# A change to a kernel

A Trainium2 kernel in raw Bass. Each change is traced through the code before it is run; then its result is given, and at the end why.

## The inputs

From the reference program:

~~~python
D_MODEL = 1024
BATCH = 1
SEQ = 1024
DEPTH = 1
DEC_BATCH = 8
DEC_SEQ = 8
PAST_LEN = 1024
PAGE_SIZE = 128
N_HEADS = 8
QK_NOPE = 64
QK_ROPE = 32
V_HEAD = 64
Q_RANK = 384
KV_RANK = 256
MLA_WIDTH = N_HEADS * V_HEAD
QK_SCALE = (QK_NOPE + QK_ROPE) ** -0.5
ROPE_BASE = 10000.0
Q_BLOCK = 128
N_GROUPS = 8
GROUP_DIM = 64
GMLP_WIDTH = N_GROUPS * GROUP_DIM
CHUNK = 128
OFF_KV = Q_RANK
OFF_KR = OFF_KV + KV_RANK
OFF_G = OFF_KR + QK_ROPE
IN_COLS = OFF_G + 2 * GMLP_WIDTH
MIX_WIDTH = MLA_WIDTH + GMLP_WIDTH
D_FF = -(-8 * D_MODEL // (3 * 256)) * 256
EPS = 1e-6
kernel_name = "hymba_mla_gmlp_decoder_step"
_drawn_inputs = setup_inputs
def setup_inputs(seed: int = 0) -> dict:
    key = jax.random.key(seed)
    ks = iter(jax.random.split(key, 32))
    f32 = jnp.float32
    def nrm(shape, scale):
        return jax.random.normal(next(ks), shape, f32) * scale
    def gain(shape):
        return 1.0 + 0.05 * jax.random.normal(next(ks), shape, f32)
    n_pages = PAST_LEN // PAGE_SIZE
    n_used = DEC_BATCH * n_pages
    n_pool = n_used + (n_used + 3) // 4
    page_table = jax.random.permutation(next(ks), n_pool)[:n_used].reshape(DEC_BATCH, n_pages).astype(jnp.int32)
    return {
        "x_prompt": nrm((BATCH, SEQ, D_MODEL), 1.0),
        "x_sample": nrm((DEC_BATCH, DEC_SEQ, D_MODEL), 1.0),
        "cache_ckv": nrm((DEPTH, n_pool, PAGE_SIZE, KV_RANK), 1.0),
        "cache_krope": nrm((DEPTH, n_pool, PAGE_SIZE, QK_ROPE), 1.0),
        "page_table": page_table,
        "norm1_g": gain((DEPTH, D_MODEL)),
        "w_in": nrm((DEPTH, D_MODEL, IN_COLS), D_MODEL ** -0.5),
        "q_norm_g": gain((DEPTH, Q_RANK)),
        "w_q_up": nrm((DEPTH, Q_RANK, N_HEADS * (QK_NOPE + QK_ROPE)), Q_RANK ** -0.5),
        "kv_norm_g": gain((DEPTH, KV_RANK)),
        "w_uk": nrm((DEPTH, KV_RANK, N_HEADS, QK_NOPE), KV_RANK ** -0.5),
        "w_uv": nrm((DEPTH, KV_RANK, N_HEADS, V_HEAD), KV_RANK ** -0.5),
        "v_norm_g": gain((DEPTH, GMLP_WIDTH)),
        "v_norm_b": nrm((DEPTH, GMLP_WIDTH), 0.02),
        "w_spatial": nrm((DEPTH, N_GROUPS, CHUNK, CHUNK), CHUNK ** -0.5),
        "b_spatial": 1.0 + nrm((DEPTH, N_GROUPS, CHUNK), 0.1),
        "out_norm_mla_g": gain((DEPTH, MLA_WIDTH)),
        "out_norm_gmlp_g": gain((DEPTH, GMLP_WIDTH)),
        "w_out": nrm((DEPTH, MIX_WIDTH, D_MODEL), MIX_WIDTH ** -0.5),
        "norm2_g": gain((DEPTH, D_MODEL)),
        "w_gate": nrm((DEPTH, D_MODEL, D_FF), D_MODEL ** -0.5),
        "w_up": nrm((DEPTH, D_MODEL, D_FF), D_MODEL ** -0.5),
        "w_down": nrm((DEPTH, D_FF, D_MODEL), D_FF ** -0.5),
        "final_norm_g": gain((D_MODEL,)),
    }
def setup_inputs(seed=0):
    import zlib
    import numpy as np
    out = dict(_drawn_inputs(seed))
    spreads = {}
    factors = {'v_norm_b': 2.873}
    for name, (base, spread) in spreads.items():
        noise = np.random.default_rng([zlib.crc32(name.encode()), seed]).standard_normal(out[name].shape)
        drawn = base * np.exp(spread * noise) if base else spread * noise
        out[name] = __import__('jax').numpy.asarray(drawn.astype(out[name].dtype))
    for name, factor in factors.items():
        out[name] = (out[name] * factor).astype(out[name].dtype)
    return out
~~~

## The kernel

This version passes the check below. Parts that the changes do not touch are left out, as marked.

~~~python
from contextlib import ExitStack
import concourse.bass as bass
from concourse import mybir
F32 = mybir.dt.float32
F32R = mybir.dt.float32r
I32 = mybir.dt.int32
ALU = mybir.AluOpType
ACT = mybir.ActivationFunctionType
AX = mybir.AxisListType
P = 128
D = 1024
SEQ = 1024
# ... lines 13 to 15 left out
KD = D // P
H = 8
NOPE, ROPE, VH = 64, 32, 64
# ... lines 19 to 53 left out
TURNS = NF // 2
HALF, SUB = T // 2, T // 4
KH = KD // 2
ROWS_OUT = [*range(KH, KD), *range(KH)]
OUT_STEPS = [(i, 2 * (i // KD) + c) for i in range(2 * KD - 2) for c in range(2)]
OUT_STEPS += [(i, c) for c in (2, 3) for i in (2 * KD - 2, 2 * KD - 1)]
ADDED_1, ADDED_2 = KD - 2, 2 * KD - 5
PROD = 7
SUMS = 14
GATE_UP = ((0, 2, 4), (1, 3, 6))
M2, M6, M4, M1, M3, M5, M7 = range(7)
A_TERMS = {M2: ((2, 1), (3, 1)), M6: ((2, 1), (0, -1)), M4: ((3, 1),), M1: ((0, 1), (3, 1)),
           M3: ((0, 1),), M5: ((0, 1), (1, 1)), M7: ((1, 1), (3, -1))}
# ... lines 67 to 75 stand in the diff
PASSES = PROD + 1
COLUMNS = ((HALF, HALF), (0, SUB), (SUB, SUB))
def rows(t):
    return P if t < NT - 1 else NS
def offsets(n):
    return [*range(0, n - P + 1, P)] + ([n - P] if n % P else [])
def tr_count(u):
    return 12 * (u // 2) + 4 * (u % 2)
# ... lines 84 to 92 left out
def build(nc, d):
    ctx = ExitStack()
    with ctx:
# ... lines 96 to 220 left out
        bufP, bufC = reg.put("bufP", [P, 2, HALF]), reg.put("bufC", [P, 2, HALF])
        bufD = Region(C0).put("bufD", [P, 2, HALF])
        reg = Region(B0, C0)
        ab = [reg.put(f"ab{b}", [P, TURNS, HALF]) for b in range(2)]
        reg = Region(A0, B0)
        ab += [reg.put(f"ab{b}", [P, TURNS, HALF]) for b in (2, 3)]
        bHL = [reg.put(f"bHL{r}", [P, 2, HALF], F32R) for r in range(RING)]
        bsum = reg.put("bsum", [P, 2, HALF])
        araw = Region(B0 + 3 * 16 * HALF * 2, C0).put("araw", [P, RING, 2, 512])
        aHL = [Region(S0 + 4096 * r).put(f"aHL{r}", [P, 2, 512], F32R) for r in range(2)]
        aHL += [Region(V0 + 8192 + 4096 * r).put(f"aHL{2 + r}", [P, 2, 512], F32R) for r in range(2)]
        part = Region(V0 + 16384, nc.sbuf_usable_end).put("part", [P, KH, HALF])
        a7, b7 = Region(B0).put("a7", [P, TURNS, 512]), ab[1]
        sqh = Region(A0).put("sqh", [P, KD, HALF])
        reg = Region(A0 + 4 * TURNS * HALF, A0 + 8 * TURNS * HALF)
        aHL += [reg.put(f"aHL{r}", [P, 2, 512], F32R) for r in range(4, 7)]
        sqy = reg.put("sqy", [P, KH, HALF])
        aHL[4:4] = [Region(B0 + 3 * 16 * HALF * 2 + 4096 * r).put(f"aHL{7 + r}", [P, 2, 512], F32R) for r in range(RING)]
# ... lines 239 to 246 left out
        def sem(name):
            return ctx.enter_context(nc.semaphore(name))
        ld_norm1, ld_const, ld_cs, ld_uk, ld_uv = (
            sem(n) for n in ("ld_norm1", "ld_const", "ld_cs", "ld_uk", "ld_uv"))
        ld_x = [sem(f"ld_x{c}") for c in range(len(CH1))]
        raw_full = [sem(f"raw_full{s}") for s in range(2)]
        cp_full = [sem(f"cp_full{s}") for s in range(CB)]
        out_v, out_ckv, out_ky = sem("out_v"), sem("out_ckv"), sem("out_ky")
        made, made_r, made_z, sp_masked, split_seen, split_hi, split_lo = (
            sem(n) for n in ("made", "made_r", "made_z", "sp_masked", "split_seen", "split_hi", "split_lo"))
        nm_sq, nm_sum, nm_pick, nm_column, nm_mean, nm_pow, nm_diag, nm_spread = (
            sem("nm_" + n) for n in ("sq", "sum", "pick", "column", "mean", "pow", "diag", "spread"))
        n1_x, n1_hi, n1_lo = (sem("n1_" + n) for n in ("x", "hi", "lo"))
        v_ready, v_gelu, v_b1, v_b2, v_ve, v_rv, v_n1, v_n2, v_fin, v_hi, v_lo = (
            sem("v_" + n) for n in ("ready", "gelu", "b1", "b2", "ve", "rv", "n1", "n2", "fin", "hi", "lo"))
        sp_ready, sp_free = sem("sp_ready"), sem("sp_free")
        u_ready, u_gelu, u_g, u_sq, u_ve, u_rv, u_gn, u_tr, u_out = (
            sem("u_" + n) for n in ("ready", "gelu", "g", "sq", "ve", "rv", "gn", "tr", "out"))
        z_ready, z_free = sem("z_ready"), sem("z_free")
        kr_a, kr_ok, kr_two, kr_hi, kr_lo = (sem("kr_" + n) for n in ("a", "ok", "two", "hi", "lo"))
        n2_x, n2_hi, n2_lo = (sem("n2_" + n) for n in ("x", "hi", "lo"))
        gen_ready, gen_free, gen_hi = sem("gen_ready"), sem("gen_free"), sem("gen_hi")
        q_nope, q_hi, q_lo, q_s = (sem("q_" + n) for n in ("nope", "hi", "lo", "s"))
        vg_ready, vg_hi, vg_free = sem("vg_ready"), sem("vg_hi"), sem("vg_free")
        s_ready, s_nm, s_exp, s_rc, s_pn, s_pd = (
            sem("s_" + n) for n in ("ready", "nm", "exp", "rc", "pn", "pd"))
        t_ready, t_hi, t_free, pv_x, o_free = (sem(n) for n in ("t_ready", "t_hi", "t_free", "pv_x", "o_free"))
        q4_ready, q4_e = sem("q4_ready"), sem("q4_e")
        s4_ready, s4_mk, s4_nm, s4_exp, s4_rc = (
            sem("s4_" + n) for n in ("ready", "mk", "nm", "exp", "rc"))
        t4_ready, t4_a, t4_b, t4_new, pv4, o4_tok, o4_ready, o4, a4, a4_e = (
            sem(n) for n in ("t4_ready", "t4_a", "t4_b", "t4_new", "pv4", "o4_tok", "o4_ready", "o4", "a4", "a4_e"))
        n3_x = sem("n3_x")
        m_hi, m_lo, w_ready, w_free = sem("m_hi"), sem("m_lo"), sem("w_ready"), sem("w_free")
        n4_sq, n4_added, rs_x = sem("n4_sq"), sem("n4_added"), sem("rs_x")
        x2_out = [sem(f"x2_out{j}") for j in range(2)]
        h2_x, t_x, x_hi, x_lo_d = (sem("x_" + n) for n in ("h2", "t", "hi", "lo_d"))
        ff_full = [sem(f"ff_full{r}") for r in range(RING)]
        s_add, cw_hi, cw_lo, prod = sem("s_add"), sem("cw_hi"), sem("cw_lo"), sem("prod")
# ... lines 286 to 291 stand in the diff
        x2s = nc.dram_tensor("x2s", (P, KD, T), F32).ap()
        acts = nc.dram_tensor("acts", (4, TURNS, P, HALF), F32).ap()
        def z_banks(g, j):
            b = 2 * g + (0 if j in (0, 3, 4, 5) else 4)
            return b
        def pair(b):
            return ps[:, b:b + 2, 0:SUB]
# ... lines 299 to 303 left out
        def raw_loads(t):
            return 16 * (TURNS + sum(LOADS[v // TURNS] for v in range(t % RING, t + 1, RING)))
        def a_made(t):
            return TURNS * A_MADE.index(t // TURNS) + t % TURNS + 1
        def block_tile(b, k):
            n = TURNS * (b - 1) + k
            return ab_full[1 + n % 3], 16 * (n // 3 + 1)
        def weights_of(t):
            k = t % TURNS
            return aHL[t % RING] if t < LAST else aHL[(LAST + k) % RING] if k < RING else aHL[k]
        def highs(t, part):
            return 2 * t + 1 + part if t < LATE else LATE + t + 1
        def lows(t):
            return highs(t, 1)
        def wait_act(engine, b, k):
# ... lines 319 to 329 stand in the diff
                s = p - M7
                return b7[:, k, SUB * s:SUB * s + SUB]
            return bsum[:, b_sum_slot(t), :] if len(B_TERMS[p]) == 2 else ab[B_TERMS[p][0][0]][:, k, :]
        def b_sum_slot(t):
            return (sums_to(B_TERMS, t) - 1) % 2
        def b_sum_before(t):
            n = sums_to(B_TERMS, t)
# ... lines 337 to 339 left out
        def adds_to(p):
            return sum(len(TARGETS[v]) for v in range(p))
        def y_block(b):
            i, j = b // 2, b % 2
            return x2[:, KH * i:KH * i + KH, HALF * j:HALF * j + HALF]
# ... lines 345 to 352 left out
        def _(sp_):
# ... lines 354 to 357 left out
            def load_x(c):
                c0, n = CH1[c]
                sp_.dma_start(x1[:, :, c0:c0 + n], d["x"][:, :, c0:c0 + n]).then_inc(ld_x[c], 16)
# ... lines 361 to 392 left out
            def fetch(b, numbers):
                for j, page in enumerate(numbers):
# ... lines 395 to 420 left out
            def load_rows(j):
                sp_.dma_start(x2[:, 2 * j:2 * j + 2, :], d["x"][:, 2 * j:2 * j + 2, :]).then_inc(ld_x[j], 16)
# ... lines 423 to 435 left out
            def gate_up(i, b):
                src = d["w_gu"][bass.ds(4 * i + b, 1), :, :].rearrange("a p n -> (a p) n")
                sp_.dma_start(wraw[:, b, :], src).then_inc(ff_full[b], 16)
# ... lines 439 to 453 left out
            def store_act(i, b, x):
                dst = acts[b, bass.ds(i, 1), :, :].rearrange("a p n -> (a p) n")
                sp_.dma_start(dst, x).then_inc(act_out[b], 16)
            def turn(i, last=False):
                sp_.wait_ge(s_add, 4 * i + 3)
                sp_.wait_ge(cw_lo, PROD * i + 1)
                if last:
                    load_down(0)
                else:
                    gate_up(i + 1, 0)
                sp_.wait_ge(blocks, 4 * i + 1)
# ... lines 465 to 484 stand in the diff
                sp_.wait_ge(blocks, 4 * i + 3)
                store_act(i, 2, bufC[:, 1, :])
                sp_.wait_ge(blocks, 4 * i + 4)
                store_act(i, 1, bufP[:, 1, :])
            def load_ab0(k0, k1):
# ... lines 490 to 496 stand in the diff
                sp_.wait_ge(act_out[b], 16 * (TURNS if k == TURNS - 1 else TURNS - 1))
                full, count = block_tile(b, k)
                if count > 16:
                    sp_.wait_ge(full, count - 16)
                sp_.dma_start(ab[b][:, k, :], acts[b, k, :, :]).then_inc(full, 16)
            def load_down(t):
                p, k = t // TURNS, t % TURNS
# ... lines 504 to 517 stand in the diff
                    turn(2 * i + (1 + r))
            turn(TURNS - 2)
            turn(TURNS - 1, last=True)
            rows_back = {2 * j + 1 + (0 if m >= KH else TURNS): m for m in range(KD) for j in (m % KH,)}
            for t in range(RING, LAST):
                sp_.wait_ge(dn_lo, 2 * (t - RING) + 1)
                load_down(t)
                n = t - RING
# ... lines 526 to 529 left out
                if n in rows_back:
# ... lines 531 to 533 left out
                    sp_.dma_start(x2[:, m, :], x2s[:, m, :]).then_inc(ld_x[m // 2], 16)
            for h, (c0, n) in enumerate(COLUMNS):
# ... lines 536 to 542 left out
        def _(pool):
            def split(n, hi, lo, width=1024, turns=0, i=0):
# ... lines 545 to 548 left out
                pool.tensor_scalar(hi, r, 1.0, 0.0, ALU.mult, ALU.add).then_inc(split_hi, 1)
                if lo is not None:
                    pool.wait_ge(split_hi, n + 1 + turns * i)
                    pool.tensor_tensor(lo, r, hi, ALU.subtract).then_inc(split_lo, 1)
# ... lines 553 to 556 left out
            def add_squares(i):
# ... lines 558 to 560 left out
                pool.tensor_tensor(sqa[:, :], sqa[:, :], sqb[:, i % 2, :], ALU.add).then_inc(n4_added, 1)
# ... lines 562 to 582 left out
            for t in range(NT + 1):
# ... lines 584 to 595 left out
                if t >= 2:
                    w = t - 2
                    pool.wait_ge(v_hi, w + 1)
                    pool.tensor_tensor(vL[:, w, :], vf[:, w, :], vH[:, w, :], ALU.subtract).then_inc(v_lo, 1)
# ... lines 600 to 628 left out
            def query_lo(p):
                for hh in range(2):
                    for c, (c0, n) in enumerate(CH):
# ... lines 632 to 634 left out
                        pool.tensor_tensor(qL[:, hh, c0:c0 + n], qt_[:, j % 3, 0:n],
                                           qH[:, hh, c0:c0 + n], ALU.subtract).then_inc(q_lo, 1)
# ... lines 637 to 647 left out
            pool.tensor_tensor(kL[NOPE:P, 1, :], kr[NOPE:P, 0:SEQ], kH[NOPE:P, 1, :],
                               ALU.subtract).then_inc(kr_lo, 1)
# ... lines 650 to 681 left out
            def add_quarter(c):
# ... lines 683 to 685 left out
                pool.tensor_tensor(sqa[:, cols], sqa[:, cols], sqb[:, 0, cols], ALU.add).then_inc(n4_added, 1)
            def weights_low(i, j, par):
                pool.wait_ge(cw_hi, PROD * i + j + 1)
                w = ws[(par + j) % 2]
                pool.tensor_tensor(w[:, 1, :], w_source(j), w[:, 0, :], ALU.subtract).then_inc(cw_lo, 1)
# ... lines 691 to 712 left out
        def _(pe):
# ... lines 714 to 723 left out
            def spread(j, bank, n):
                pe.wait_ge(nm_diag, j + 1)
                for i, o in enumerate(offsets(n)):
# ... lines 727 to 810 left out
            for m in range(KQ + KC + 1):
                pe.wait_ge(split_lo, N_IN + m + 1)
                s = m % 2
                for c, (c0, n) in enumerate(CH):
# ... lines 815 to 945 left out
            def sample_scores(g):
# ... lines 947 to 957 left out
                for r in range(KC):
                    for part in range(2):
                        for i in range(2):
                            b = 2 * g + i
                            nc.tensor.matmul(ps[NS * i:NS * i + NS, bank + part, :].rearrange("p (g n) -> p g n", g=4),
                                             qlat[:, r, NS * b:NS * b + NS],
                                             cp[b % CB][:, 4 * part:4 * part + 4, P * r:P * r + P],
                                             start=r == 0, stop=False)
                for part in range(2):
                    for j in range(BLOCKS):
                        n = slice(ROPE * j, ROPE * j + ROPE)
                        for i in range(2):
                            b = 2 * g + i
                            out = ps[NS * i:NS * i + NS, bank + part, :].rearrange("p (g n) -> p g n", g=4)
                            nc.tensor.matmul(out[:, :, n], qz[j // 2][:, j % 2, b, :],
                                             cp[b % CB][:, 4 * part:4 * part + 4, 2 * KVR:REC],
# ... lines 974 to 1053 left out
            def row_sums(g, bank, sources, at):
                for i, o in enumerate(at):
                    for x, src in enumerate(sources):
# ... lines 1057 to 1059 left out
            for q, (i, c) in enumerate(OUT_STEPS):
# ... lines 1061 to 1072 left out
                for j, k in enumerate(MIXED):
# ... lines 1074 to 1083 left out
                elif q == 2 * KD + 2:
                    pe.wait_ge(nm_diag, J_N4 + 1)
                    for x in range(2):
                        for j, o in enumerate(offsets(SUB)):
# ... lines 1088 to 1165 left out
            def token_sums(h, sources, bank, n, gap):
                for x, src in enumerate(sources):
                    for i, o in enumerate(offsets(n)):
# ... lines 1169 to 1171 left out
            def token_spread(h, banks):
                pe.wait_ge(nm_diag, J_N5 + h + 1)
                n = COLUMNS[h][1]
                for x, b in enumerate(banks):
                    for c in range(0, SUB, P):
                        a, z = SUB * x + c, min(SUB * x + c + P, SUB * x + SUB)
                        while a < z:
                            i = next(i for i, o in enumerate(offsets(n)) if o <= a < o + P)
                            o = offsets(n)[i]
                            e = min(z, o + P)
                            last = nc.tensor.matmul(ps[:, b, a - SUB * x:e - SUB * x], ones[:, :],
                                                    diag5[:, i, a - o:e - o], start=True, stop=True)
                            a = e
                last.then_inc(nm_spread, 1)
# ... lines 1186 to 1192 stand in the diff
                    token_spread(0, (5, 7))
                elif t == LATE + 5:
                    pe.wait_ge(n5_add, 9)
                    token_sums(1, [sqt[:, 0, 0, :]], 0, SUB, 0)
                elif t == LATE + 8:
                    token_spread(1, (2,))
                pe.wait_ge(dn_lo, lows(t))
                w, x = weights_of(t), bHL[t % RING]
                for o in range(KH):
                    if p == M7 + 1 and k == 0:
# ... lines 1203 to 1205 left out
                        pe.wait_ge(dn_ev, KH * (p - 1) + o + 1)
                    elif k == 0:
                        pe.wait_ge(added, SUMS * TURNS + o - 3)
                    at = slice(P * o, P * o + P)
                    for s in range(2) if p < M7 else (p - M7,):
                        cols = slice(SUB * s, SUB * s + SUB) if p < M7 else slice(0, SUB)
                        last = mm3(ps[:, 2 * o + s, 0:SUB], w[:, 0, at], w[:, 1, at], x[:, 0, cols], x[:, 1, cols],
# ... lines 1213 to 1219 stand in the diff
                    if o == 0:
                        pe.wait_ge(y_last, KH + i + 1)
                        nc.tensor.matmul(ps[:, 1 + 2 * i, 500:501], sqy[:, 0, SUB + c:SUB + c + P], ones[:, 0:1],
                                         start=True, stop=False)
                    last = nc.tensor.matmul(ps[:, 1 + 2 * i, 500:501], sqt[:, 1, o, c:c + P], ones[:, 0:1],
                                            start=False, stop=o == KH - 1)
            last.then_inc(nm_sum, 1)
# ... lines 1227 to 1229 left out
        def _(act):
# ... lines 1231 to 1234 left out
            def squares1(c):
                c0, n = CH1[c]
                act.wait_ge(ld_x[c], 16)
# ... lines 1238 to 1318 left out
            for c, (c0, n) in enumerate(CH):
# ... lines 1320 to 1365 left out
            def move_weighed(u):
                p, hh, blk = u // 4, u // 2 % 2, u % 2
                act.wait_ge(pv_x, tr_count(u + 1))
                part = slice(VH * hh, VH * hh + VH)
                hi(aT[part, p, 512 * blk:512 * blk + 512], ps[part, 6 + u % 2, :]).then_inc(o_free, 1)
# ... lines 1371 to 1485 left out
            def weights_high(i, j, par):
# ... lines 1487 to 1490 left out
                if j in (0, 1, 5):
                    b = {0: 0, 1: 1, 5: 3}[j]
                    act.wait_ge(ff_full[b], 16 * i + 16)
# ... lines 1494 to 1513 left out
            def silu(i, x, sums):
                act.wait_ge(added, SUMS * i + sums)
                nc.scalar.activation(x, x, ACT.Silu).then_inc(gated, 1)
# ... lines 1517 to 1536 left out
            silu(0, bufC[:, 0, :], 1)
# ... lines 1538 to 1541 left out
            silu(0, bufD[:, 0, :], 7)
            weights_high(1, 0, 1)
            silu(0, bufC[:, 0, :], 11)
            silu(0, bufP[:, 0, :], 13)
            def down_high(t):
                p, k = t // TURNS, t % TURNS
                if t >= LAST + RING:
                    act.wait_ge(dn_lo, 2 * LAST)
                    act.wait_ge(b_sum, sums_to(B_TERMS, LAST + TURNS - 1))
                elif t >= RING:
                    step_done(act, t - RING)
                elif t < 2:
                    act.wait_ge(cw_lo, PROD * (TURNS - 1) + 4)
                    act.wait_ge(s_add, 4 * TURNS)
                else:
                    act.wait_ge(prod, 2 * PROD * TURNS - 2)
# ... lines 1558 to 1564 stand in the diff
                if t < RING:
                    act.wait_ge(prod, 2 * PROD * TURNS - (0 if t else 2))
                elif t >= LAST + RING:
                    step_done(act, t - RING)
                if p >= M7:
                    act.wait_ge(b_sum, sums_to(B_TERMS, LAST + k))
                    x = act_of(t)
                elif len(B_TERMS[p]) == 2:
                    act.wait_ge(b_sum, sums_to(B_TERMS, t))
                    x = act_of(t)
                else:
                    b = B_TERMS[p][0][0]
                    wait_act(act, b, k)
                    x = ab[b][:, k, :]
                hi(bHL[t % RING][:, 0, 0:SUB if p >= M7 else HALF], x).then_inc(dn_hi, 1)
            def step_done(engine, t):
                p, k = t // TURNS, t % TURNS
                if k == TURNS - 1:
                    engine.wait_ge(dn, sums_done(p, KH - 1))
                else:
                    engine.wait_ge(dn, (TURNS - 1 + KH) * p + k + 1)
            def turn(i, par, last=False):
                weights_high(i, 1, par)
                keep_p1(i, 0)
                weights_high(i, 2, par)
                keep_p1(i, 1)
                silu(i, bufC[:, 0, :], 1)
# ... lines 1592 to 1603 stand in the diff
                for r in range(2):
                    turn(2 * i + (1 + r), 1 - r)
            turn(TURNS - 2, 1)
            turn(TURNS - 1, 0, last=True)
            act_high(1)
            def keep_product(p):
                if p == 0:
                    act.wait_ge(act_out[1], 16 * TURNS)
                    act.wait_ge(act_out[3], 16 * TURNS)
                else:
                    act.wait_ge(y_add, adds_to(p))
                for o in range(KH):
                    act.wait_ge(dn, sums_done(p, o))
                    hi(halves(part[:, o, :]), pair(2 * o)).then_inc(dn_ev, 1)
# ... lines 1618 to 1620 left out
            for t in range(2, STEPS):
                if t < LATE:
                    down_high(t)
                act_high(t)
                if t % TURNS == RING - 2 and TURNS <= t < LATE:
                    keep_product(t // TURNS - 1)
                if t == LAST + 1:
                    act.wait_ge(dn_lo, 2 * LAST)
                    act.wait_ge(b_sum, sums_to(B_TERMS, LAST + TURNS - 1))
                    act.wait_ge(y_add, adds_to(M5))
# ... lines 1631 to 1638 stand in the diff
                    for x in range(2):
                        hi(rs5[:, SUB * x:SUB * x + SUB], ps[:, 5 + 2 * x, 0:SUB]).then_inc(rs_x, 1)
                elif t == LATE + 4:
                    act.wait_ge(y_last, KH)
                    square(sqt[:, 0, :, :], slice(0, KH), slice(0, SUB), n5_sq)
            for o in range(KH):
                act.wait_ge(y_last, KH + o + 1)
                square(sqt[:, 1, o, :], o, slice(SUB, HALF), n5_t)
        @block.vector
        def _(dve):
            def scaled(out, x, gain, factor):
                return nc.vector.scalar_tensor_tensor(out, x, gain, factor, ALU.mult, ALU.mult)
            def columns(j, bank, width, n, picked=diag):
# ... lines 1652 to 1665 left out
                nc.vector.tensor_reduce(sums[:, 0:k], picked[:, 0:k, :], AX.X, ALU.add).then_inc(nm_column, 1)
                dve.wait_ge(nm_column, j + 1)
                nc.vector.tensor_scalar(ms[:, j % 4, 0:k], sums[:, 0:k], 1.0 / width, EPS,
                                        ALU.mult, ALU.add).then_inc(nm_mean, 1)
# ... lines 1670 to 1682 left out
            def norm1(c):
# ... lines 1684 to 1686 left out
                for k in range(KD + 1):
# ... lines 1688 to 1690 left out
                    if k:
                        dve.wait_ge(n1_hi, KD * c + k)
                        nc.vector.tensor_tensor(hL[:, k - 1, c0:c0 + n], x1[:, k - 1, c0:c0 + n],
                                                hH[:, k - 1, c0:c0 + n], ALU.subtract).then_inc(n1_lo, 1)
            def weights_lo(n, lo, hi):
                dve.wait_ge(split_hi, n + 1)
                nc.vector.tensor_tensor(lo, raw[:, n % 2, :], hi, ALU.subtract).then_inc(split_lo, 1)
# ... lines 1698 to 1704 left out
            for t in range(NT + 1):
                if t == 2:
                    norm1(3)
                if t < NT:
# ... lines 1709 to 1714 left out
                    nc.vector.tensor_scalar(ve[0:m, t % 4:t % 4 + 1], mv[0:m, s, 1:2], EPS, None,
                                            ALU.add).then_inc(v_ve, 1)
                if t >= 1:
# ... lines 1718 to 1720 left out
                    nc.vector.tensor_scalar(x, x, mv[0:m, w % 2, 0:1], rv[0:m, w % 4:w % 4 + 1], ALU.subtract,
# ... lines 1722 to 1725 left out
                    nc.vector.tensor_tensor(x, x, vgb[0:m, 1, :], ALU.add).then_inc(v_fin, 1)
# ... lines 1727 to 1729 left out
            for g in range(G):
                dve.wait_ge(sp_ready, g + 1)
                nc.vector.tensor_scalar(mix[:, 0:8, GD * g:GD * g + GD],
                                        ps[:, 4 + g % 4, :].rearrange("p (c n) -> p c n", c=8),
                                        bs[:, g:g + 1], None, ALU.add).then_inc(sp_free, 1)
            dve.wait_ge(sp_ready, G + 1)
            grp = "p (g n) -> p g n"
            nc.vector.tensor_tensor(mix[0:NS, 8, :].rearrange(grp, g=G), ps[0:NS, 4, :].rearrange(grp, g=G),
                                    bs8[:, :].unsqueeze(2).broadcast_to((NS, G, GD)), ALU.add).then_inc(sp_free, 1)
            dve.wait_ge(sp_free, G + 1)
            for t in range(NT + 1):
# ... lines 1741 to 1745 left out
                if t >= 1:
# ... lines 1747 to 1749 left out
                    nc.vector.tensor_scalar(ve[0:m, s], ssq[0:m, s], 1.0 / GW, EPS, ALU.mult,
                                            ALU.add).then_inc(u_ve, 1)
# ... lines 1752 to 1765 left out
            def low2(j):
# ... lines 1767 to 1769 left out
                nc.vector.tensor_tensor(lo[:, :, c0:c0 + n], x[:, :, c0:c0 + n], h[:, :, c0:c0 + n],
                                        ALU.subtract).then_inc(n2_lo, 1)
# ... lines 1772 to 1775 left out
            def rope_key(c):
# ... lines 1777 to 1786 left out
                nc.vector.tensor_tensor(kr[NOPE:QK, cols], kr[NOPE:QK, cols], qr2[NOPE:QK, 0:n],
                                        ALU.add).then_inc(kr_ok, 1)
# ... lines 1789 to 1797 left out
            nc.vector.tensor_tensor(kL[NOPE:P, 0, :], kr[NOPE:P, 0:SEQ], kH[NOPE:P, 0, :],
                                    ALU.subtract).then_inc(kr_lo, 1)
            def move_gen(p, i):
# ... lines 1801 to 1811 left out
                else:
                    c0 = 512 * i
                    for hh in range(2):
                        dve.wait_ge(gen_hi, 4 * p + 2 * i + hh + 1)
                        ins = nc.vector.tensor_tensor(kL[0:NOPE, hh, c0:c0 + 512],
                                                      ps[NOPE * hh:NOPE * hh + NOPE, i % 4, :],
                                                      kH[0:NOPE, hh, c0:c0 + 512], ALU.subtract)
                    ins.then_inc(gen_free, 1)
            def move_values(p):
                flat = "p x n -> p (x n)"
                for j in range(2):
                    dve.wait_ge(vg_hi, 2 * p + j + 1)
                    nc.vector.tensor_tensor(hvL[:, 4 * j:4 * j + 4, :].rearrange(flat), ps[:, 4 + j, :],
                                            hvH[:, 4 * j:4 * j + 4, :].rearrange(flat),
                                            ALU.subtract).then_inc(vg_free, 1)
# ... lines 1827 to 1846 left out
            def move_turned(u):
                blk = u % 2
                for kt in range(4 * (blk + 1)):
# ... lines 1850 to 1857 left out
                    nc.vector.tensor_tensor(pTL[:, x % 4, c0:512], ps[:, 4 + x % 2, c0:512],
                                            pTH[:, x % 4, c0:512], ALU.subtract).then_inc(t_free, 1)
# ... lines 1860 to 1878 left out
            def sample_max(g):
# ... lines 1880 to 1882 left out
                nc.vector.tensor_tensor(new, new, smask[:, g, :], ALU.add).then_inc(s4_mk, 1)
# ... lines 1884 to 1935 left out
            def mixed_low(c, js):
                cols = slice(SUB * c, SUB * c + SUB)
                for j in js:
# ... lines 1939 to 1941 left out
                    nc.vector.scalar_tensor_tensor(mL[:, k, cols], x[:, k % KG, cols], gain[:, k % KG:k % KG + 1],
                                                   mH[:, k, cols], ALU.mult, ALU.subtract).then_inc(m_lo, 1)
            def add_rows(q):
# ... lines 1945 to 1947 left out
                dve.wait_ge(ld_x[m // 2], 32)
                dve.wait_ge(w_ready, q + 1)
                nc.vector.tensor_tensor(x, x, ps[:, q % 4, 0:SUB], ALU.add).then_inc(w_free, 1)
# ... lines 1951 to 1963 left out
            def weight_sums(i):
                a, s2 = wraw, wsum
                dve.wait_ge(ff_full[2], 16 * i + 16)
                dve.wait_ge(ff_full[3], 16 * i + 16)
                if not (isinstance(i, int) and i == 0):
                    dve.wait_ge(cw_lo, PROD * i - 3)
                nc.vector.tensor_tensor(s2[:, 0, :], a[:, 2, :], a[:, 3, :], ALU.add).then_inc(s_add, 1)
                dve.wait_ge(ff_full[0], 16 * i + 16)
                dve.wait_ge(s_add, 4 * i + 1)
                nc.vector.tensor_tensor(s2[:, 1, :], s2[:, 0, :], a[:, 0, :], ALU.subtract).then_inc(s_add, 1)
                nc.vector.tensor_tensor(a[:, 2, :], a[:, 0, :], a[:, 2, :], ALU.subtract).then_inc(s_add, 1)
            def last_sum(i):
                dve.wait_ge(cw_lo, PROD * i + 2)
                dve.wait_ge(s_add, 4 * i + 2)
                nc.vector.tensor_tensor(wraw[:, 1, :], wraw[:, 1, :], wsum[:, 1, :],
                                        ALU.subtract).then_inc(s_add, 1)
            def row_means(g, bank, out):
                dve.wait_ge(nm_sum, J_N4 + g + 1)
                k = out.shape[1]
                nc.vector.tensor_scalar(out, ps[:, bank, 500:500 + k], 1.0 / D, EPS,
                                        ALU.mult, ALU.add).then_inc(nm_mean, 1)
# ... lines 1985 to 1990 left out
            def operand_low(j, x, cols, his):
                dve.wait_ge(x_hi, his)
                nc.vector.tensor_tensor(xL[j][:, :, cols], x, xH[j][:, :, cols], ALU.subtract).then_inc(x_lo_d, 1)
            def rows_low(j, x, ks):
                for k in ks:
                    dve.wait_ge(x_hi, (7, 12)[j - 4] + k)
                    nc.vector.tensor_tensor(xL[j][:, k, :], x[:, k, :], xH[j][:, k, :],
                                            ALU.subtract).then_inc(x_lo_d, 1)
# ... lines 1999 to 2006 left out
            def add_squares(i):
                dve.wait_ge(n4_sq, i + 1)
                dve.wait_ge(n4_added, ADDED_1 + i - KD - 1)
                nc.vector.tensor_tensor(sqa[:, :], sqa[:, :], sqb[:, i % 2, :], ALU.add).then_inc(n4_added, 1)
# ... lines 2011 to 2029 left out
            def weights_low(j):
                dve.wait_ge(cw_hi, j + 1)
                nc.vector.tensor_tensor(ws[j % 2][:, 1, :], w_source(j), ws[j % 2][:, 0, :],
                                        ALU.subtract).then_inc(cw_lo, 1)
# ... lines 2034 to 2040 left out
            def t1(s):
                dve.wait_ge(h2_x, (3 + 2 * s) * KH)
                dve.wait_ge(x_lo_d, 1)
                nc.vector.tensor_tensor(b11[:, :, halfs[s]], b12[:, :, halfs[s]], b11[:, :, halfs[s]],
                                        ALU.subtract).then_inc(t_x, 1)
            def t2(s):
                dve.wait_ge(h2_x, 6 * KH)
                dve.wait_ge(x_lo_d, 3 + s)
                nc.vector.tensor_tensor(b11[:, :, halfs[s]], b22[:, :, halfs[s]], b11[:, :, halfs[s]],
                                        ALU.subtract).then_inc(t_x, 1)
# ... lines 2051 to 2063 left out
            def summed(i, out, x, g, b, count, sums):
                dve.wait_ge(prod, 2 * PROD * i + count)
                dve.wait_ge(added, SUMS * i + sums)
                nc.vector.tensor_tensor(halves(out[:, g, :]), halves(x[:, g, :]), pair(b + 2 * g),
                                        ALU.add).then_inc(added, 1)
            def block11(i, g):
                dve.wait_ge(kept, 2 * i + (g + 1))
                if isinstance(i, int) and i == 0:
                    dve.wait_ge(prod, 3 + g)
                    nc.vector.tensor_tensor(halves(bufC[:, g, :]), halves(bufP[:, g, :]), pair(4 + 2 * g),
                                            ALU.add).then_inc(added, 1)
                else:
# ... lines 2076 to 2079 left out
                    summed(i, bufC, bufP, g, 4, 3 + g, 0)
            def u2(i, g):
                summed(i, bufP, bufP, g, 0, 7 + g, g + 1)
            def u3(i, g):
# ... lines 2084 to 2087 left out
                summed(i, bufC, bufP, g, 0, 9 + g, g + 3)
            def block22_u4(i, g):
# ... lines 2090 to 2096 left out
                summed(i, bufD, bufC, g, 4, 5 + g, g + 5)
                summed(i, bufP, bufP, g, 4, 5 + g, 2 * g + 7)
            def block21(i, g):
                summed(i, bufC, bufC, g, 0, 11 + g, 2 * g + 7)
# ... lines 2101 to 2106 left out
            def t3(ks):
                dve.wait_ge(h2_x, 6 * KH)
                dve.wait_ge(t_x, 4)
                nc.vector.tensor_tensor(b12[:, ks, :], b22[:, ks, :], b12[:, ks, :], ALU.subtract).then_inc(t_x, 1)
# ... lines 2111 to 2126 left out
            times(0, bufC, 1, 2)
            dve.wait_ge(x_lo_d, 6)
            nc.vector.tensor_tensor(b21, b21, b11, ALU.subtract).then_inc(t_x, 1)
# ... lines 2130 to 2136 left out
            for k in range(KH):
                dve.wait_ge(x_hi, 11)
                nc.vector.tensor_tensor(xL[6][:, k, :], b22[:, k, :], xH[6][:, k, :], ALU.subtract).then_inc(x_lo_d, 1)
# ... lines 2140 to 2143 left out
            times(0, bufC, 3, 12)
# ... lines 2145 to 2147 left out
            def turn(i, last=False):
# ... lines 2149 to 2152 left out
                times(i, bufC, 1, 2)
                for g in range(2):
                    u2(i, g)
                for g in range(2):
                    u3(i, g)
                for g in range(2):
                    block22_u4(i, g)
                times(i, bufD, 2, 10)
# ... lines 2161 to 2171 stand in the diff
                    down_low(1)
                times(i, bufP, 4, 14)
# ... lines 2174 to 2186 stand in the diff
                terms = () if p >= M7 else B_TERMS[p]
                if p == M5:
                    nc.vector.tensor_tensor(b7[:, k, :], ab[2][:, k, :], ab[3][:, k, :], ALU.add).then_inc(b_sum, 1)
                elif len(terms) == 2:
                    if (before := b_sum_before(t)) is not None:
                        dve.wait_ge(dn_lo, 2 * before + 2)
                    for b, _ in terms:
                        wait_act(dve, b, k)
                    nc.vector.tensor_tensor(bsum[:, b_sum_slot(t), :], ab[terms[0][0]][:, k, :],
                                            ab[terms[1][0]][:, k, :],
                                            ALU.add if terms[1][1] > 0 else ALU.subtract).then_inc(b_sum, 1)
            def down_low(t):
                if t < LATE:
                    dve.wait_ge(dn_hi, highs(t, 0))
                    w = weights_of(t)
                    nc.vector.tensor_tensor(w[:, 1, :], w_down(t), w[:, 0, :], ALU.subtract).then_inc(dn_lo, 1)
# ... lines 2203 to 2217 stand in the diff
            turn(TURNS - 2)
            turn(TURNS - 1, last=True)
            def fold(x, rows, ready):
                dve.wait_ge(n5_sq, ready)
                nc.vector.tensor_tensor(x[:, 0:rows, :], x[:, 0:rows, :], x[:, rows:2 * rows, :],
                                        ALU.add).then_inc(n5_add, 1)
            def token_means(h):
# ... lines 2225 to 2227 left out
                nc.vector.tensor_scalar(ms5[:, h, 0:k], total, 1.0 / D, EPS,
                                        ALU.mult, ALU.add).then_inc(nm_mean, 1)
# ... lines 2230 to 2245 left out
            def add_last(s, o):
                dve.wait_ge(dn, sums_done(M7 + s, o))
                dve.wait_ge(y_add, adds_to(M7))
                x = x2[:, o, SUB * s:SUB * s + SUB]
                nc.vector.tensor_tensor(x, x, ps[:, 2 * o + s, 0:SUB], ALU.add).then_inc(y_last, 1)
            for t in range(2, STEPS):
                down_sum(t)
# ... lines 2253 to 2277 stand in the diff
                    for k in range(2):
                        scale_y(0, k)
                elif t == LATE + 5:
                    fold(sqt[:, 0, :, :], 2, 4)
                    dve.wait_ge(n5_add, 7)
                    fold(sqt[:, 0, :, :], 1, 4)
                    dve.wait_ge(n5_add, 8)
                    nc.vector.tensor_tensor(sqt[:, 0, 0, :], sqt[:, 0, 0, :], sqy[:, 0, 0:SUB],
                                            ALU.add).then_inc(n5_add, 1)
                elif t in (LATE + 4, LATE + 6, LATE + 7):
                    k = 2 * (t - LATE - 4) + 2 if t == LATE + 4 else 2 * (t - LATE - 4)
                    for k in range(k, k + 2):
                        scale_y(0, k)
                elif t == LATE + 9:
                    token_means(1)
            down_low(STEPS - 1)
# ... lines 2294 to 2307 left out
def kernel(**inputs):
# ... lines 2309 to 2353 left out
    arr["w_dn"] = a["w_down"][0].reshape(TURNS, 2, P, 2, 512).transpose(3, 1, 0, 2, 4).reshape(4, TURNS, P, 512)
# ... lines 2355 to 2390 left out
~~~

## The check

Each version is built for the chip and then run in the instruction-level simulator with its race detector on. The run must end, and the outputs must be finite and agree with the reference within bounds. A version can fail by a data race, a semaphore race, a deadlock, NaN or inf, wrong values, a read of memory that it has not written, or a refusal by the build. The simulator fills memory that was never written with NaN and refuses most reads of bytes that still belong to an earlier tile.

## Change 1, to the kernel above

~~~diff
--- before.py
+++ after.py
@@ -67,9 +67,10 @@
 B_TERMS = {M2: ((0, 1),), M6: ((0, 1), (1, 1)), M4: ((2, 1), (0, -1)), M1: ((0, 1), (3, 1)),
            M3: ((1, 1), (3, -1)), M5: ((3, 1),), M7: ((2, 1), (3, 1))}
 TARGETS = {M2: ((2, 1), (3, -1)), M6: ((3, 1),), M4: ((0, 1), (2, 1)), M1: ((0, 1), (3, 1)),
-           M3: ((1, 1), (3, 1)), M5: ((0, -1), (1, 1)), M7: ((0, 1),)}
+           M3: ((1, 1), (3, 1)), M5: ((1, 1), (0, -1)), M7: ((0, 1),)}
 STEPS = (PROD + 1) * TURNS
 RING = 4
+SLOTS = (0, 2, 3, 1)
 LAST, LATE = STEPS - 2 * TURNS, STEPS - TURNS
 A_MADE = (M2, M6, M1, M7, M5)
 LOADS = {p: 3 if p == M3 else 0 if p == M7 else len(A_TERMS[p]) for p in range(PROD)}
@@ -286,6 +287,7 @@
         kept, added, gated, blocks = sem("kept"), sem("added"), sem("gated"), sem("blocks")
         act_out = [sem(f"act_out{b}") for b in range(4)]
         ab_full = [sem(f"ab_full{b}") for b in range(4)]
+        ab_last = sem("ab_last")
         a_sum, b_sum, dn_hi, dn_lo = (sem(n) for n in ("a_sum", "b_sum", "dn_hi", "dn_lo"))
         dn, dn_ev, y_add, y_last = (sem(n) for n in ("dn", "dn_ev", "y_add", "y_last"))
         n5_sq, n5_add, n5_t, n5_x = sem("n5_sq"), sem("n5_add"), sem("n5_t"), sem("n5_x")
@@ -319,11 +321,11 @@
             if b:
                 engine.wait_ge(*block_tile(b, k))
             else:
-                engine.wait_ge(ab_full[0], 16 if k < TURNS - 1 else 32)
+                engine.wait_ge(ab_full[0] if k < TURNS - 1 else ab_last, 16)
         def sums_to(terms, t):
             return sum(len(terms[v // TURNS]) == 2 for v in range(t + 1))
         def w_down(t):
-            return a7[:, t % TURNS, :] if t >= LAST else araw[:, t % RING, 0, :]
+            return a7[:, t % TURNS, :] if t >= LAST else araw[:, SLOTS[t % RING], 0, :]
         def act_of(t):
             p, k = t // TURNS, t % TURNS
             if p >= M7:
@@ -465,20 +467,20 @@
                 store_act(i, 0, bufC[:, 1, :])
                 sp_.wait_ge(cw_lo, PROD * i + 5)
                 if last:
-                    load_down(2)
+                    load_down(1)
                 else:
                     gate_up(i + 1, 2)
                 sp_.wait_ge(cw_lo, PROD * i + 6)
                 if last:
-                    load_down(3)
                     load_ab0(0, TURNS - 1)
+                    load_down(2)
                 else:
                     gate_up(i + 1, 3)
                 sp_.wait_ge(blocks, 4 * i + 2)
                 store_act(i, 3, bufD[:, 1, :])
                 sp_.wait_ge(cw_lo, PROD * i + 7)
                 if last:
-                    load_down(1)
+                    load_down(3)
                     load_ab0(TURNS - 1, TURNS)
                 else:
                     gate_up(i + 1, 1)
@@ -490,7 +492,7 @@
                 if k0 == 0:
                     sp_.wait_ge(prod, 2 * PROD * (TURNS - 1) + 4)
                 sp_.wait_ge(act_out[0], 16 * k1)
-                sp_.dma_start(ab[0][:, k0:k1, :], acts[0, k0:k1, :, :].rearrange("t p n -> p t n")).then_inc(ab_full[0], 16)
+                sp_.dma_start(ab[0][:, k0:k1, :], acts[0, k0:k1, :, :].rearrange("t p n -> p t n")).then_inc(ab_full[0] if k0 == 0 else ab_last, 16)
             def load_tile(b, k):
                 if b > 1 and k == 0:
                     sp_.wait_ge(prod, 2 * PROD * TURNS)
@@ -504,14 +506,14 @@
                 if p == M7:
                     return
                 for x, (a, _) in enumerate(A_TERMS[p]):
-                    sp_.dma_start(araw[:, t % RING, x, :], d["w_dn"][a, k, :, :]).then_inc(ff_full[t % RING], 16)
+                    sp_.dma_start(araw[:, SLOTS[t % RING], x, :], d["w_dn"][a, k, :, :]).then_inc(ff_full[SLOTS[t % RING]], 16)
                 if p == M3:
                     if k == 0:
                         sp_.wait_ge(b_sum, sums_to(B_TERMS, t - 1))
                         sp_.wait_ge(dn_hi, 2 * TURNS * M1)
                         sp_.wait_ge(dn_lo, 2 * TURNS * M1)
-                    sp_.dma_start(a7[:, k, :], d["w_dn"][1, k, :, :]).then_inc(ff_full[t % RING], 16)
-                    sp_.dma_start(araw[:, t % RING, 1, :], d["w_dn"][3, k, :, :]).then_inc(ff_full[t % RING], 16)
+                    sp_.dma_start(a7[:, k, :], d["w_dn"][1, k, :, :]).then_inc(ff_full[SLOTS[t % RING]], 16)
+                    sp_.dma_start(araw[:, SLOTS[t % RING], 1, :], d["w_dn"][3, k, :, :]).then_inc(ff_full[SLOTS[t % RING]], 16)
             turn(0)
             with sp_.Fori(0, (TURNS - 3) // 2) as i:
                 for r in range(2):
@@ -1186,7 +1188,7 @@
             for t in range(STEPS):
                 p, k = t // TURNS, t % TURNS
                 if t == LAST + 7:
-                    pe.wait_ge(n5_add, 6)
+                    pe.wait_ge(n5_add, 4)
                     pe.wait_ge(dn_ev, KH * M7)
                     token_sums(0, [sqh[:, 0, :]], 1, HALF, 0)
                 elif t == LAST + 9:
@@ -1213,7 +1215,7 @@
                                    k == 0, k == TURNS - 1)
                     if k == TURNS - 1 or o == KH - 1:
                         last.then_inc(dn, 1)
-            pe.wait_ge(n5_add, 2)
+            pe.wait_ge(n5_add, 6)
             for o in range(KH):
                 pe.wait_ge(n5_t, o + 1)
                 for i, c in enumerate(offsets(SUB)):
@@ -1558,7 +1560,7 @@
                 if len(A_TERMS[p]) == 2:
                     act.wait_ge(a_sum, a_made(t))
                 else:
-                    act.wait_ge(ff_full[t % RING], raw_loads(t))
+                    act.wait_ge(ff_full[SLOTS[t % RING]], raw_loads(t))
                 hi(weights_of(t)[:, 0, :], w_down(t)).then_inc(dn_hi, 1)
             def act_high(t):
                 p, k = t // TURNS, t % TURNS
@@ -1592,12 +1594,12 @@
                 for j in (3, 4, 5, 6):
                     weights_high(i, j, par)
                 silu(i, bufD[:, 0, :], 7)
-                silu(i, bufC[:, 0, :], 11)
                 if last:
                     down_high(0)
                     act_high(0)
                     down_high(1)
-                else:
+                silu(i, bufC[:, 0, :], 11)
+                if not last:
                     weights_high(i + 1, 0, 1 - par)
                 silu(i, bufP[:, 0, :], 13)
             with act.Fori(0, (TURNS - 3) // 2) as i:
@@ -1631,8 +1633,8 @@
                     square(sqy[:, :, :], slice(KH, KD), slice(0, HALF), n5_sq)
                 elif t == LAST + 3:
                     square(sqh[:, KH:KD, :], slice(KH, KD), half1, n5_sq)
-                elif t == LAST + 5:
-                    act.wait_ge(y_add, adds_to(M7))
+                elif t == LAST + 4:
+                    act.wait_ge(y_add, adds_to(M5) + 1)
                     square(sqh[:, 0:KH, :], slice(0, KH), half1, n5_sq)
                 elif t == LATE + 1:
                     act.wait_ge(nm_spread, J_N5 + 1)
@@ -2161,11 +2163,10 @@
                 if last:
                     down_sum(0)
                     down_sum(1)
+                    down_low(0)
                 for g in range(2):
                     block21(i, g)
                 times(i, bufC, 3, 12)
-                if last:
-                    down_low(0)
                 for g in range(2):
                     block12(i, g)
                 if last:
@@ -2174,13 +2175,13 @@
             def down_sum(t):
                 p, k = t // TURNS, t % TURNS
                 if p < M7 and len(A_TERMS[p]) == 2:
-                    dve.wait_ge(ff_full[t % RING], raw_loads(t))
-                    x = araw[:, t % RING, :, :]
+                    dve.wait_ge(ff_full[SLOTS[t % RING]], raw_loads(t))
+                    x = araw[:, SLOTS[t % RING], :, :]
                     nc.vector.tensor_tensor(x[:, 0, :], x[:, 0, :], x[:, 1, :],
                                             ALU.add if A_TERMS[p][1][1] > 0 else ALU.subtract).then_inc(a_sum, 1)
                 elif p == M3:
-                    dve.wait_ge(ff_full[t % RING], raw_loads(t))
-                    nc.vector.tensor_tensor(a7[:, k, :], a7[:, k, :], araw[:, t % RING, 1, :],
+                    dve.wait_ge(ff_full[SLOTS[t % RING]], raw_loads(t))
+                    nc.vector.tensor_tensor(a7[:, k, :], a7[:, k, :], araw[:, SLOTS[t % RING], 1, :],
                                             ALU.subtract).then_inc(a_sum, 1)
             def act_sum(t):
                 p, k = t // TURNS, t % TURNS
@@ -2203,15 +2204,15 @@
                 dve.wait_ge(dn_hi, highs(t, 1))
                 x = bHL[t % RING][:, :, 0:SUB if t >= LAST else HALF]
                 nc.vector.tensor_tensor(x[:, 1, :], act_of(t), x[:, 0, :], ALU.subtract).then_inc(dn_lo, 1)
-            def add_parts(p):
+            def add_part(p, x):
+                b, sign = TARGETS[p][x]
                 dve.wait_ge(dn_ev, KH * (p + 1))
-                for x, (b, sign) in enumerate(TARGETS[p]):
-                    for j in range(2):
-                        dve.wait_ge(ld_x[2 * (b // 2) + j], 64)
-                    if adds_to(p) + x:
-                        dve.wait_ge(y_add, adds_to(p) + x)
-                    nc.vector.tensor_tensor(y_block(b), y_block(b), part[:, :, :],
-                                            ALU.add if sign > 0 else ALU.subtract).then_inc(y_add, 1)
+                for j in range(2):
+                    dve.wait_ge(ld_x[2 * (b // 2) + j], 64)
+                if adds_to(p) + x:
+                    dve.wait_ge(y_add, adds_to(p) + x)
+                nc.vector.tensor_tensor(y_block(b), y_block(b), part[:, :, :],
+                                        ALU.add if sign > 0 else ALU.subtract).then_inc(y_add, 1)
             with dve.Fori(0, (TURNS - 3) // 2) as i:
                 for r in range(2):
                     turn(2 * i + (1 + r))
@@ -2253,25 +2254,25 @@
                 act_sum(t)
                 if t >= 3:
                     down_low(t - 1)
-                if t % TURNS == RING - 1 and TURNS <= t < LATE:
-                    add_parts(t // TURNS - 1)
-                if t == LAST + 4:
-                    fold(sqy, 2, 1)
-                    dve.wait_ge(n5_add, 1)
-                    fold(sqy, 1, 1)
+                if TURNS <= t < LATE and t % TURNS in range(RING - 1, RING - 1 + len(TARGETS[t // TURNS - 1])):
+                    add_part(t // TURNS - 1, t % TURNS - RING + 1)
+                if t == LAST + 5:
+                    fold(sqh[:, KH:KD, :], 2, 2)
                 elif t == LAST + 6:
-                    fold(sqh[:, KH:KD, :], 2, 2)
-                elif t == LAST + 8:
                     fold(sqh[:, 0:KH, :], 2, 3)
-                    dve.wait_ge(n5_add, 4)
+                elif t == LAST + 7:
+                    dve.wait_ge(n5_add, 2)
                     nc.vector.tensor_tensor(sqh[:, 0:2, :], sqh[:, 0:2, :], sqh[:, KH:KH + 2, :],
                                             ALU.add).then_inc(n5_add, 1)
-                    dve.wait_ge(n5_add, 5)
+                    dve.wait_ge(n5_add, 3)
                     fold(sqh, 1, 3)
                 elif t == LATE:
                     token_means(0)
                 elif t == LATE + 1:
                     token_diagonals(0)
+                    fold(sqy, 2, 1)
+                    dve.wait_ge(n5_add, 5)
+                    fold(sqy, 1, 1)
                 elif t == LATE + 3:
                     for o in range(KH):
                         add_last(0, o)
~~~

### Trace

1. Hunks in order.
- TARGETS[M5] is swapped to block 1 first; `SLOTS = (0, 2, 3, 1)` is added.
- A semaphore `ab_last` is added, and `wait_act` uses it for tile 10 of `ab[0]`.
- `w_down`, the `araw` loads, `down_high` and `down_sum` go through SLOTS, in both `araw` and `ff_full`.
- The last SP turn reorders `load_down(1..3)` and `load_ab0`.
- PE waits `n5_add` 4 at LAST+7 and 6 at the end.
- Act moves `silu(C,11)` behind `down_high(0)`, `act_high(0)`, `down_high(1)`. The square of `sqh[:,0:KH]` moves to LAST+4, with wait `adds_to(M5)+1`.
- DVE moves `down_low(0)` before `block21`, makes `add_parts` into `add_part` on separate steps, and reorders the folds.

2. Numbers. D_FF is 2816 and TURNS is 11, which matches NF = 22. STEPS = 88, LAST = 66, LATE = 77. M2..M7 in step order are 0 to 6.

3. Does the slot permutation keep the counts? SLOTS is a bijection, so each residue t%4 keeps one slot and one `ff_full`. Each `ff_full[b]` gets 11 gate/up loads, so `raw_loads(0)` = 16·(11+2) = 208 and `raw_loads(1)` = 208, now on `ff_full[2]`. At t = 4 slot 0 is reloaded after `dn_lo >= 1`, the weight low of t = 0. At t = 65 the slot of t = 61 is reloaded after `dn_lo >= 123`, the weight low of t = 61. The M3 loads write `a7` and `araw[:, SLOTS[..], 1, :]`, and the `down_sum` that reads them uses the same index. The counts agree throughout.

4. Are the first loads late enough for the old tenants? The gate/up places are b = 0 after `cw_lo` +1, b = 2 after +5, b = 3 after +6, b = 1 after +7. The new loads are t = 0 → slot 0 at +1, t = 1 → slot 2 at +5, t = 2 → slot 3 at +6, t = 3 → slot 1 at +7. Each load goes into the slot that the `gate_up` of the same branch would refill.

5. `aHL` indices 4..7 lie in `araw` itself, written by `down_high` for t ≥ 70. Could one overwrite a permuted slot still in use? `act.wait_ge(dn_lo, 2 * LAST)` demands all lows for t < 66, whatever their slot, and `w_down` is `a7` from 66 on. That wait closes it.

6. `ab_last`: its one writer is `load_ab0(10,11)`, +16, and its one printed waiter is k = 10. `ab_full[0]` now gets 16 from the ten-tile load only, and every printed wait on it is 16. `block_tile` uses `ab_full[1..3]`. So each of the two loads has its own semaphore, as the Trainium skill's DMA page asks for transfers in flight together. The declared semaphores come to roughly 155, under the 256 per core.

7. Last turn: can `down_low(0)` before `block21` close a circle? DVE first waits `dn_hi >= 1`, then `dn_hi >= 2`. Act gives 1 in `down_high(0)`: `cw_lo` 74, `s_add` 44, `a_sum` 1. The `a_sum` comes from `down_sum(0)`, earlier on DVE.
`act_high(0)` waits `prod >= 152`, the twelfth product of the turn, and `ab_full[0] >= 16`.
Act's `silu(D,7)`, which `times(i, bufD, 2, 10)` needs, stands before it. PE's products 11 and 12 go to banks 0 to 3, whose previous contents are consumed by `u3` (prod 9 and 10), also earlier on DVE. `block21` with g = 1 itself waits for count 12, so nothing new is asked of PE. The PE-side waits are left out, but the sums before this point already include all ten up to `block22_u4`.

8. SP's side: `load_ab0(0,10)` comes after `cw_lo` +6 and waits `prod` 144 and `act_out[0]` 160. Before it SP waits only `blocks` +1, from `times(C,1)`, and `cw_lo` +5. `blocks` +2 and +3 come later on SP, so SP does not wait on the DVE work that waits on it. `down_sum(1)` needs `load_down(1)`, at +5, also earlier. No cycle here.

9. After that, act runs `silu(C,11)` once `block21` has given `added` 11, then `silu(P,13)` after `block12`, then `act_high(1)`. DVE's `down_low(1)` wants `dn_hi` 3 and 4 and stands after `block12`. Act's order gives 1, 2, 3 (`down_high(1)`), 4 (`act_high(1)`), which matches `highs`. The moved writes to `aHL[0]`, `aHL[1]` and `bHL[0]` keep their explicit waits, `cw_lo`, `s_add` and `prod`; for `bHL[0]` the removed precedence of `silu(C,11)` gave, through `added` 11, about `prod` 151, weaker than 152. For `aHL[0]` and `aHL[1]` the region's earlier tenant is in left-out lines, and the written waits on sums and lows are the ones meant to cover it.

10. `add_part`: at t = 11(p+1)+3 comes x = 0, and at +4 x = 1 if there are two targets. The first trip is t = 14, 15 for M2; a middle one t = 25 alone for M6; the last t = 69, 70 for M5. `y_add` still runs in `adds_to(p)+x` order. `part` is overwritten by `keep_product(p)` at 11(p+1)+2 after `y_add >= adds_to(p)`, so both adds of p−1 are done.

11. Square at LAST+4: it reads rows 0..KH of `half1`. COLUMNS[0] = (HALF, HALF), so that is `y_block(1)`. Its last writer is now the first add of M5, number `adds_to(M5)+1`; the second writes block 0, other columns, and M7 goes to block 0. The wait fits. DVE issues that add at LAST+3, needing `dn_ev` 24 from act's `keep_product(M5)` at LAST+2. Act at LAST+4 waits on nothing later. The target `sqh` lies in `ab[2]`, whose last readers are covered by the `b_sum` and `dn_lo` waits at LAST+1.

12. `n5_add`: LAST+5 gives 1, LAST+6 gives 2, LAST+7 waits 2, gives 3, waits 3, gives 4. LATE+1 gives 5, waits 5, gives 6; LATE+5 gives 7, 8, 9. PE's 4 names the final `sqh[:,0]`, 6 the final `sqy`, 9 the final `sqt`. `n5_sq` readiness 1, 2, 3, 4 belongs to `sqy`, upper `sqh`, lower `sqh`, `sqt`. The read of `sqy[:,0,0:SUB]` at LATE+5 stands behind `n5_add >= 8`.

13. Does PE at LAST+7 wait for something behind itself? DVE LAST+7 needs `down_low(LAST+6)`, hence act LAST+6, hence `dn` for LAST+2, already issued. PE's later wait on `nm_diag` at LAST+9 needs DVE LATE+1 and thus act LATE, `dn` for LAST+7; the sqy folds come after `token_diagonals(0)` and delay nothing there.

14. No fault was found. The riskiest new access is the early square of block 1, closed by `act.wait_ge(y_add, adds_to(M5) + 1)` with the swapped TARGETS; the next is `down_low(0)` ahead of `block21`, closed by `block21` needing the same product count. Left-out uses of `ab_full[0]` or of slots by t%RING are the remaining doubt. The forecast is a pass.

Verdict before the run: it passes the check (chance of passing: 86 in 100).

### Result

The version passed the check. It also gave the right result on a Trainium2 chip.

## Why change 1 passed

A near version failed with a semaphore race:

~~~text
SemaphoreRace: Activation (I-11828) waits for semaphore $238 ab_full0 >= 16, which can be met by SP (I-1467) (incremented it to 16) and also by SP (I-1476) (incremented it to 32): on hardware the wait may pass after either.
~~~

From that version to this one:

~~~diff
--- before.py
+++ after.py
@@ -288,4 +288,5 @@
         act_out = [sem(f"act_out{b}") for b in range(4)]
         ab_full = [sem(f"ab_full{b}") for b in range(4)]
+        ab_last = sem("ab_last")
         a_sum, b_sum, dn_hi, dn_lo = (sem(n) for n in ("a_sum", "b_sum", "dn_hi", "dn_lo"))
         dn, dn_ev, y_add, y_last = (sem(n) for n in ("dn", "dn_ev", "y_add", "y_last"))
@@ -321,5 +322,5 @@
                 engine.wait_ge(*block_tile(b, k))
             else:
-                engine.wait_ge(ab_full[0], 16 if k < TURNS - 1 else 32)
+                engine.wait_ge(ab_full[0] if k < TURNS - 1 else ab_last, 16)
         def sums_to(terms, t):
             return sum(len(terms[v // TURNS]) == 2 for v in range(t + 1))
@@ -492,5 +493,5 @@
                     sp_.wait_ge(prod, 2 * PROD * (TURNS - 1) + 4)
                 sp_.wait_ge(act_out[0], 16 * k1)
-                sp_.dma_start(ab[0][:, k0:k1, :], acts[0, k0:k1, :, :].rearrange("t p n -> p t n")).then_inc(ab_full[0], 16)
+                sp_.dma_start(ab[0][:, k0:k1, :], acts[0, k0:k1, :, :].rearrange("t p n -> p t n")).then_inc(ab_full[0] if k0 == 0 else ab_last, 16)
             def load_tile(b, k):
                 if b > 1 and k == 0:
~~~

The place most easily broken is the load of `ab[0]`, made by two `load_ab0` transfers: tiles 0 to 9, then tile 10. In the near version both increment `ab_full[0]`, and the message names an Activation wait for 16 that SP's increment to 16 or its increment to 32 can meet. That wait likely belongs to `act_high(0)`, through `wait_act`; the message gives ids only. The printed SP lines hold the second transfer for `cw_lo`, `blocks` and `act_out[0]`, none of which names Activation's wait or the first transfer's increment.

The rule comes from the message, and the DMA page of the Trainium skill gives the hardware ground: engines of a transfer finish independently, so two in flight on one semaphore can fill a count together. This version sends tile 10 to `ab_last`, so each semaphore receives a single 16 and each printed wait is for 16.

The kernel before the change has the shared semaphore too and passes. There `act_high(0)` stood after `silu(i, bufC[:, 0, :], 11)`, whose sum on DVE follows `down_sum(1)`, fed by `load_down(1)`, issued after the first `load_ab0`. That chain holds the wait back until `load_down(1)` has landed, though it orders the second increment after neither the wait nor the first increment. The move of `silu` took that chain away, and so did the move of `load_down(1)` ahead of the first `load_ab0`.

The trace in hindsight. Step 6 decided it: one writer and one 16 for each of `ab_full[0]` and `ab_last`. One statement is false, without harm: step 8 says that SP waits "only" for `blocks` +1 and `cw_lo` +5 before the load, but the turn opens with `sp_.wait_ge(s_add, 4 * i + 3)` and `sp_.wait_ge(cw_lo, PROD * i + 1)`; the pass shows that neither closes a cycle. The recount holds: `raw_loads(0)` 208, `cw_lo` 74, `prod` 152, `dn_lo` 123 and 132, M5's adds at 69 and 70.

Step 6's room under 256 is smaller than it reads: the message numbers `ab_full0` as 238, and fifteen printed names follow it in the near version, so with `ab_last` the highest is likely 254. Step 9 rested for the earlier tenant of `aHL[0]` and `aHL[1]` on left-out lines, as did step 7 for PE's waits. The pass settles both for the simulator, and the closing doubt over left-out uses of `ab_full[0]` too.

To carry over. When a consumer's wait is moved earlier among its engine's instructions, recheck each semaphore that two DMAs increment and on which the wait is for less than their total: something must hold the second transfer until the wait for the first has passed or the first's increment has fully arrived, or hold the wait itself until the first's increment has fully arrived, or each needs its own semaphore.
